# A change to a kernel

A Trainium2 kernel in raw Bass. Each change is traced through the code before it is run; then its result is given, and at the end why.

## The inputs

From the reference program:

~~~python
D_MODEL = 1024
BATCH = 1
SEQ = 512
DEPTH = 2
GRID_W = 64
CTX_LEN = 256
N_EVEN = (DEPTH + 1) // 2
N_ODD = DEPTH // 2
EPS = 1e-6
ML_HEADS = 4
ML_DK = 64
ML_DV = 128
ML_CHUNK = 64
SC_WIDTH = D_MODEL // 2
CONV_K = 3
HYB_SIZES = (ML_HEADS * ML_DK, ML_HEADS * ML_DK, ML_HEADS * ML_DV, ML_HEADS * ML_DV, 4 * ML_HEADS, SC_WIDTH, SC_WIDTH, SC_WIDTH)
HYB_IN = sum(HYB_SIZES)
HYB_OUT = ML_HEADS * ML_DV + SC_WIDTH
ATT_HEADS = 16
KV_HEADS = 4
HEAD_DIM = 64
ATT_IN = (ATT_HEADS + 2 * KV_HEADS) * HEAD_DIM
Q_BLOCK = 128
ROPE_THETA = 10000.0
MLP_HIDDEN = 4 * D_MODEL
DEPTH_2 = 1
CHUNK = 64
N_MEM = 256
SB_HEADS = 8
SB_HEAD_DIM = 64
SB_WIDTH = SB_HEADS * SB_HEAD_DIM
SB_BLOCK = 128
CONV_CH = 256
CONV_WIDTH = 31
SSM_CH = 256
SSM_GROUP = 16
SSM_GROUPS = SSM_CH // SSM_GROUP
SSM_STATE = 64
MIX_WIDTH = SB_WIDTH + CONV_CH + SSM_CH
IN_PROJ = 3 * SB_WIDTH + 2 * CONV_CH + SSM_CH
XA_HEADS = 4
XA_HEAD_DIM = D_MODEL // XA_HEADS
XA_WIDTH = XA_HEADS * XA_HEAD_DIM
def setup_inputs(seed=0):
    out = dict(first_inputs(seed))
    for name, value in second_inputs(seed + 1).items():
        if name != "x":
            out[name + "_2"] = value
    return out
def setup_inputs(seed=0):
    import zlib
    import numpy as np
    out = dict(_drawn_inputs(seed))
    spreads = {}
    factors = {'mlstm_norm_g': 6.261,
     'q_norm_g': 8.0,
     'k_norm_g': 8.0,
     'norm_mix_g_2': 6.666,
     'sb_q_norm_g_2': 8.0,
     'sb_k_norm_g_2': 8.0,
     'conv_dw_b_2': 7.826,
     'conv_ln_g_2': 8.0,
     'conv_ln_b_2': 8.0,
     'ssm_lam_re_2': 8.0,
     'ssm_lam_im_2': 3.111,
     'ssm_log_dt_2': 4.075,
     'ssm_b_re_2': 4.426,
     'ssm_b_im_2': 4.128,
     'ssm_c_re_2': 4.698,
     'ssm_c_im_2': 4.089,
     'branch_norm_g_2': 7.237,
     'norm_xa_g_2': 8.0,
     'norm_mem_g_2': 8.0,
     'xa_q_norm_g_2': 8.0,
     'xa_k_norm_g_2': 8.0,
     'norm_ffn_g_2': 8.0}
    for name, (base, spread) in spreads.items():
        noise = np.random.default_rng([zlib.crc32(name.encode()), seed]).standard_normal(out[name].shape)
        drawn = base * np.exp(spread * noise) if base else spread * noise
        out[name] = __import__('jax').numpy.asarray(drawn.astype(out[name].dtype))
    for name, factor in factors.items():
        out[name] = (out[name] * factor).astype(out[name].dtype)
    return out
~~~

## The kernel

This version passes the check below. Parts that the changes do not touch are left out, as marked.

~~~python
from contextlib import ExitStack
import numpy as np
import concourse.bass as bass
from concourse import mybir
F32 = mybir.dt.float32
F32R = mybir.dt.float32r
ALU = mybir.AluOpType
ACT = mybir.ActivationFunctionType
AX = mybir.AxisListType
P = 128
D = 1024
KC = D // P
NCTX = 256
NX = 512
NT = NCTX + NX
# ... lines 16 to 22 left out
SB_HEADS = 8
CONV_W = 31
FFN_GROUPS = (8, 8, 6)
RING = 4
AHEAD = 3
# ... lines 28 to 36 left out
C_ONE, C_ID, C_BLK, C_MF, C_MB, C_TRI, C_NEG, C_MS = range(8)
# ... lines 38 to 40 left out
    at, numbers = 0, {}
# ... lines 42 to 51 left out
ACT_ONCE = {n: i + 1 for i, n in enumerate(("ada_row0", "ada_row1", "ada_row2", "rho_rows", "k_tok", "cols_read", "row_exp", "mask_set", "sel_set", "v_high", "att_fixed", "lag_out"))}
PE_ONCE = {n: i + 1 for i, n in enumerate(("k_turn", "row_cols", "lag_sums"))}
PLAN = []
# ... lines 55 to 68 left out
PLAN = _plan()
def first(kind, nth=0):
    at = [i for i, (k, _) in enumerate(PLAN) if k == kind]
# ... lines 72 to 74 left out
T_OUT2 = first("out2")
# ... lines 76 to 78 left out
T_POWERS = T_U2 - 5
LAST_TILE = len(PLAN)
def block_program(nc, wstream, adastream, xin, mem, cvec, pcols, consts, ropes, ssm, small, out):
    stack = ExitStack()
    with stack:
        sems = {}
        def S(name):
            if name not in sems:
                sems[name] = stack.enter_context(nc.semaphore(name))
            return sems[name]
        base = nc.sbuf_base + (-nc.sbuf_base) % 64
        at = [base]
        def sb(name, shape, dt=F32, offset=None):
            size = 4 * int(np.prod(shape[1:]))
            if offset is None:
                offset = at[0]
                at[0] += size + (-size) % 32
            assert offset + size <= nc.sbuf_usable_end, (name, offset, size)
            return nc.alloc_sbuf_tensor_at(name, shape, dt, offset=offset)
        X = sb("X", [P, KC, NT])
        ha_at = at[0]
# ... lines 100 to 118 left out
        EPSC = sb("EPSC", [P, 2])
        arena = at[0]
# ... lines 121 to 138 left out
        PS = nc.alloc_psum_tensor("PS", [P, 8, 512], F32)
        def const(i, rows=P, cols=P):
            return CST[0:rows, i, 0:cols]
# ... lines 142 to 169 left out
        per = {"T": 16, "A": 8, "V": 8}
# ... lines 171 to 206 left out
        REC = tiny("REC", [P, 2, ML_HEADS])
# ... lines 208 to 243 left out
        PROBS = [(XR[:, 2 * i:2 * i + 2, 0:256], XR[:, 4 + 2 * i:6 + 2 * i, 0:256], X[:, 4 + 2 * i:6 + 2 * i, 0:256])
# ... lines 245 to 273 left out
        QS = sb("QS", [P, 4, NX], offset=arena + 16384)
        KS = sb("KS", [P, 4, NX], offset=arena + 24576)
        VS = sb("VS", [P, 4, NX], offset=arena + 32768)
# ... lines 277 to 283 left out
        CH = sb("CH", [P, 2, NX + 32], offset=arena + 49152)
        YS = sb("YS", [P, 2, NX], offset=arena + 45056)
        SQ2 = sb("SQ2", [P, 2, NX], offset=arena + 53504)
# ... lines 287 to 293 stand in the diff
        CP = sb("CP", [P, 2, KC, P], offset=ha_at + 16384)
        SSM = sb("SSM", [P, 4, KC, 32], offset=arena + 68864)
        PW = sb("PW", [P, 2, KC, 32], offset=ada_at + 6144)
        KER = sb("KER", [P, 2, P], offset=ada_at + 6144)
        LAG = sb("LAG", [P, KC, P], offset=ha_at + 32768)
        U4 = sb("U4", [P, KC, P], offset=ha_at + 45056)
        PX = sb("PX", [P, 2, KC, 64], offset=arena + 67840)
        DTM = sb("DTM", [P, 2, NX], offset=ha_at + 24576)
        IN = sb("IN", [P, 2, NX], offset=ha_at + 28672)
# ... lines 303 to 327 left out
        class Head:
            def __init__(self, name, jobs, sq, hr, ht):
                self.name, self.jobs, self.sq, self.hr, self.ht = name, jobs, sq, hr, ht
                self.first_square = [sum(len(j[1]) for j in jobs[:i]) for i in range(len(jobs) + 1)]
        jobs2 = [(i, [((QS if i < 4 else KS)[:, i % 4, :], PC["qs8"] if i < 4 else PC["sbkg"])], NX, C_BLK, HEAD_DIM)
                 for i in range(8)]
        jobs2 += [(10 + 2 * h, [(KM[:, 2 * h + i, :], PC["xkg"] + i) for i in range(2)], NCTX, C_ONE, 256) for h in range(4)]
        HEADS2 = Head("hm", jobs2, SQ2, HR2, HT2)
        HEADS3 = Head("hq", [(1 + 2 * h, [(XQ[:, 2 * h + i, :], PC["xqg"] + i) for i in range(2)], NX, C_ONE, 256)
                             for h in range(4)], SQ3, HR3, HT3)
# ... lines 338 to 344 stand in the diff
        WITH_STATE = [n < N_ML - 2 for n in range(N_ML)]
        DONE = [n for n in range(N_ML) if SECOND[n]]
        CONV_ORDER = [2, 3, 0, 1]
# ... lines 348 to 361 left out
        def _(sp):
# ... lines 363 to 398 left out
            def stretch(t, end):
                if (end - t) // 16 > 0:
                    with sp.Fori(0, (end - t) // 16) as q:
                        for j in range(16):
                            weights(t + j, q)
                    t += (end - t) // 16 * 16
                for j in range(t, end):
                    weights(j)
# ... lines 407 to 435 left out
            stretch(T_OUT1 + 8, T_POWERS - 2)
            sp.wait_ge(S("turns_ready"), 1)
            load(SSM[:, :, :, :], ssm, "side_in")
            stretch(T_POWERS - 2, T_OUT2 + 2)
            sp.wait_ge(S("tile_done"), T_OUT2)
            by_group = U4[:, :, :].rearrange("p (g q) n -> p q g n", q=4)
# ... lines 442 to 453 stand in the diff
                    sp.wait_ge(S("y_read"), g)
                for q in range(4):
# ... lines 456 to 462 stand in the diff
            sp.wait_ge(S("out_done"), 16 * KC)
        @block.gpsimd
        def _(pool):
            def low(t, q=0):
                pool.wait_ge(S("w_hi"), q * 4 + t + 1)
                for half in (slice(0, TILE // 2), slice(TILE // 2, TILE)):
# ... lines 469 to 471 left out
            def lows(t, end):
                if (end - t) // 4 > 0:
                    with pool.Fori(0, (end - t) // 4) as q:
                        for j in range(4):
                            low(t + j, q)
                    t += (end - t) // 4 * 4
                for j in range(t, end):
                    low(j)
            lows(0, 25 + AHEAD)
            pool.wait_ge(S("act_once"), ACT_ONCE["cols_read"])
# ... lines 482 to 490 left out
            for j, i in enumerate(CONV_ORDER):
                pool.wait_ge(S("conv_hi"), j + 1)
                pool.tensor_tensor(HB[:, i, 1, :], CO[:, i, :], HB[:, i, 0, :].bitcast(F32),
                                   ALU.subtract).then_inc(S("conv_lo"), 1)
            lows(25 + AHEAD, T_OUT1 + AHEAD)
            def head_low(j):
# ... lines 497 to 499 left out
                pool.tensor_tensor(lo, HJOBS[j][2], hi.bitcast(F32), ALU.subtract).then_inc(S("hn_low"), 1)
            head_low(6)
            for g in range(6 * ATT_HEADS):
# ... lines 503 to 505 left out
                high, rest, full = PROBS[g % 3]
                pool.tensor_tensor(rest, full, high.bitcast(F32), ALU.subtract).then_inc(S("att_prob"), 1)
            lows(T_OUT1 + AHEAD, T_TURNS)
            linked = [0]
            def link(ins):
                linked[0] += 1
                ins.then_inc(S("pool_link"), 1)
                pool.wait_ge(S("pool_link"), linked[0])
# ... lines 514 to 574 left out
            for n in range(4):
                now = into_state(3 - n)
                power_products(*before, *now, R_LR, R_AI)
                low(T_POWERS + 2 + 2 * n)
                a = power_sums(*now)
                link(a)
# ... lines 581 to 587 stand in the diff
            pool.tensor_copy(before[0], SSM[:, 2])
            link(tt(before[1], ZERO[:, 0:1].unsqueeze(2).to_broadcast([P, KC, 32]), SSM[:, 3], ALU.subtract))
            for n in range(1, 4):
                now = out_of_state(n)
                power_products(*before, *now, R_LR, R_AI)
# ... lines 593 to 599 stand in the diff
            def ada_rows(g):
                chunk = range(g * ADA_ROWS, (g + 1) * ADA_ROWS)
                for group in sorted({early_group(i) for i in chunk}):
                    pe.wait_ge(S(f"early_in{group}"), 64)
                for k in range(KC):
                    for j, i in enumerate(chunk):
# ... lines 606 to 608 left out
            def ada_columns(g):
                pe.wait_ge(S("act_once"), ACT_ONCE[f"ada_row{g}"])
# ... lines 611 to 757 left out
            def row_turns():
# ... lines 759 to 763 left out
                pe.wait_ge(S("act_once"), ACT_ONCE["rho_rows"])
# ... lines 765 to 771 left out
            def mlstm():
# ... lines 773 to 800 left out
                def sums(n):
# ... lines 802 to 881 left out
            def mix0_ready(k):
# ... lines 883 to 888 left out
                else:
                    pe.wait_ge(S("conv_lo"), CONV_ORDER.index(k - 4) + 1)
# ... lines 891 to 920 left out
            pe.wait_ge(S("act_once"), ACT_ONCE["att_fixed"])
# ... lines 922 to 950 left out
            def att_values(g):
                n, kb = g // 6, g % 6
                kv = kv_of(n)
                high, rest, _ = PROBS[g % 3]
# ... lines 955 to 1010 left out
            def conv_point(m):
                pe.wait_ge(S("cv_act"), 1)
                pe.wait_ge(S("cv_var_read"), 1)
                if m:
                    pe.wait_ge(S("cv_out"), 1)
                for c in range(2):
                    mm = pe.matmul(PS[:, 6, :], SMALL[:, c * 256 + m * P:c * 256 + (m + 1) * P], CY[:, c, :],
                                   start=(c == 0), stop=(c == 1))
                mm.then_inc(S("cv_point"), 1)
# ... lines 1020 to 1022 left out
            for i in range(SLOTS2):
# ... lines 1024 to 1032 left out
                    t += 4
                for j, job in enumerate(HEADS2.jobs[:-1]):
                    if job[0] == i - 1:
# ... lines 1036 to 1055 stand in the diff
                            mm = pe.matmul(PS[32 * q:32 * q + 32, 7, g * P:(g + 1) * P], SSM[:, part, 4 * g + q, :],
                                           CP[:, part, 4 * g + q, :], start=(part == 0), stop=(part == 1))
                mm.then_inc(S("pe_once"), 1)
            def state_out(g):
# ... lines 1060 to 1066 stand in the diff
                    c, o = 4 * g + q, q * P
                    pe.matmul(PS[:, 7, o:o + P], LAG[:, c, :], U4[:, c, :], start=True, stop=True)
                    for part in range(2):
                        mm = pe.matmul(PS[:, 7, o + 1:o + P], CP[:, part, c, :], XX[:, part, o:o + P - 1], start=False,
                                       stop=True, skip_group_check=True)
                mm.then_inc(S("y_done"), 1)
            for g in range(4):
                pe.wait_ge(S("powers"), 1)
                pe.wait_ge(S("hm_scaled"), len(HEADS2.jobs) - 1)
                if g >= 2:
                    pe.wait_ge(S("bt_ready"), g - 1)
                for i in range(4):
                    c, part = 4 * (g % 2) + i, g // 2
                    mm = pe.transpose(PS[:, 4 + g % 2, i * P:(i + 1) * P], X[:, c, part * P:(part + 1) * P], const(C_ID))
# ... lines 1081 to 1130 stand in the diff
                pe.matmul(PS[:, MIX_BANK[g], :], const(C_ONE), SQM[:, k % 2, :], start=MIX_FIRST[k],
                          stop=MIX_LAST[k]).then_inc(S("mix_sum"), 1)
            pe.wait_ge(S("bu_read"), 2)
# ... lines 1134 to 1141 left out
            pe.wait_ge(S("sb_weights"), 4 * SB_HEADS)
            pe.wait_ge(S("sb_out"), 4)
# ... lines 1144 to 1147 left out
            def mix_ready(m):
# ... lines 1149 to 1152 left out
                pe.wait_ge(S("mix_lo"), MIX_ORDER.index(m) + 1)
# ... lines 1154 to 1222 left out
        def _(act):
            def high(t, q=0):
                if isinstance(q, int) and q * per["T"] + t >= LAST_TILE:
                    return
                act.wait_ge(S(f"w_in{t % RAW_RING}"), q * (per["T"] * 16 // RAW_RING) + 16 * (t // RAW_RING + 1))
                if t >= RING or not isinstance(q, int):
                    act.wait_ge(S("tile_done"), q * per["T"] + t - RING + 1)
                act.activation(HL[:, t % RING, 0, :], RAW[:, t % RAW_RING, :], ACT.Copy).then_inc(S("w_hi"), 1)
# ... lines 1231 to 1233 left out
            def evac(t, regions, dst, func=ACT.Copy, scale=1.0, sem="free_A"):
# ... lines 1235 to 1238 left out
            def square(n, k, lo, hi, sem, value):
# ... lines 1240 to 1242 left out
                act.activation(SQ[:, k % 2, lo:hi], X[:, k, lo:hi], ACT.Square).then_inc(S("norm_sq"), 1)
# ... lines 1244 to 1247 left out
            def norm_root(n, regions):
# ... lines 1249 to 1253 left out
                act.activation(r, r, ACT.Exp, scale=-0.5).then_inc(S("norm_rsqrt"), 1)
# ... lines 1255 to 1292 left out
            act.activation(prm(R_DT), pc(PC["ldt"], KC), ACT.Exp).then_inc(S("prm_act"), 1)
            act.wait_ge(S("prm_dve"), 1)
            act.activation(prm(R_MAG), prm(R_T0), ACT.Exp).then_inc(S("prm_act"), 1)
            act.wait_ge(S("prm_dve"), 2)
            act.activation(prm(R_SIN), prm(R_T1), ACT.Sin)
            act.activation(prm(R_T2), prm(R_T1), ACT.Sin, scale=0.5).then_inc(S("prm_act"), 1)
# ... lines 1299 to 1301 left out
            act.activation(CVE[:, :, :], CV[:, :, :], ACT.Exp, scale=-1.0).then_inc(S("c_exp"), 1)
# ... lines 1303 to 1305 left out
            act.activation(CB[:, :, :], PS[:, 0:4, :].rearrange("p (v b) n -> p v (b n)", v=2),
                           ACT.Copy).then_inc(S("c_rows_read"), 1)
# ... lines 1308 to 1392 left out
            def first_half(n):
                d, b = ML_STEPS[n]
                act.wait_ge(S("inverse"), n + 1)
                for h in range(ML_HEADS):
                    a = act.activation(HS[:, b, h, :], numerators()[:, h // 2, h % 2, 0:ML_DV], ACT.Copy,
                                       scale=REC[:, n % 2, h:h + 1])
# ... lines 1399 to 1454 left out
            def head_rsqrt(j):
# ... lines 1456 to 1462 left out
                act.activation(r, r, ACT.Exp, scale=-0.5).then_inc(S("hn_rsqrt"), 1)
                act.wait_ge(S("hn_rsqrt"), 3 * j + 2)
                act.activation(spans(R2[:, j % 2, 0:hi - lo]), r, ACT.Square).then_inc(S("hn_rsqrt"), 1)
            def values_high():
# ... lines 1467 to 1472 left out
                act.activation(VH[:, :, :, 0:64], VA[:, :, :].rearrange("p b (k d) -> p b k d", d=64),
                               ACT.Copy).then_inc(S("act_once"), 1)
            def fixed_keys(k):
                act.activation(H(k)[64:P, :, 0:256], const(C_ID)[64:P, 64:65].unsqueeze(1).to_broadcast([64, 2, 256]), ACT.Copy)
            def fixed_queries():
                act.activation(IDR[:, :], const(C_ID), ACT.Copy)
                act.wait_ge(S("moved"), MOVED["keys"])
                act.activation(QC[64:P, :, :], const(C_ID)[64:P, 0:1].unsqueeze(1).to_broadcast([64, 3, NX]),
                               ACT.Copy).then_inc(S("act_once"), 1)
            def head_high(j):
                act.wait_ge(S("hn_ready"), j + 1)
                act.activation(HSPLIT[j][0], HJOBS[j][2], ACT.Copy).then_inc(S("hn_high"), 1)
# ... lines 1485 to 1497 left out
                    act.sem_inc(S("free_A"), 1)
# ... lines 1499 to 1511 left out
            def att_exp(g):
                high, _, full = PROBS[g % 3]
# ... lines 1514 to 1516 left out
                act.activation(full, halves(PS[:, 4 + g % 2, :]), ACT.Exp, scale=HEAD_DIM ** -0.5).then_inc(S("att_exp"), 1)
                act.wait_ge(S("att_exp"), g + 1)
                act.activation(high, full, ACT.Copy).then_inc(S("att_ph"), 1)
            def att_high(c):
                act.wait_ge(S("att_out"), 2 * c + 2)
                act.activation(H(c)[:, 0, NCTX:NT], RC[:, :], ACT.Copy).then_inc(S("att_high"), 1)
# ... lines 1523 to 1551 left out
                act.sem_inc(S("free_A"), 1)
            def heads_rsqrt(hd, j):
# ... lines 1554 to 1558 left out
                act.wait_ge(S(hd.name + "_rsqrt"), (3 if hd is HEADS2 else 2) * j + 1)
                act.activation(hd.hr[:, j % 2, 0:n], hd.hr[:, j % 2, 0:n], ACT.Exp,
                               scale=-0.5).then_inc(S(hd.name + "_rsqrt"), 1)
# ... lines 1562 to 1566 left out
            for i in range(2):
                tile(t)
                act.activation(UU[:, i, :].rearrange("p (i j) -> p i j", i=4),
                               bank(t % 2, "x").rearrange("p (j i) -> p i j", i=4), ACT.Copy).then_inc(S("free_A"), 1)
                t += 1
            for i in range(2):
                tile(t)
                act.activation(HT2[:, i, :], bank(t % 2, "x"), ACT.Exp, scale=-1.0).then_inc(S("free_A"), 1)
# ... lines 1575 to 1606 left out
            act.wait_ge(S("hm_scaled"), len(HEADS2.jobs) - 1)
            rsqrt([(HT2[:, 0, :], PS[:, 6, :])], 256, "cv_rsqrt")
            act.wait_ge(S("cv_rsqrt"), 1)
            act.activation(HT2[:, 0, :], HT2[:, 0, :], ACT.Exp, scale=-0.5).then_inc(S("cv_rsqrt"), 1)
# ... lines 1611 to 1617 left out
            for c in range(2):
                a = act.activation(CH[:, c, 0:NX], CY[:, c, :], ACT.Exp, scale=-1.0)
            a.then_inc(S("cv_exp"), 1)
            t += 8
            for g in range(4):
# ... lines 1623 to 1659 stand in the diff
                if 2 <= k < 6:
                    act.wait_ge(S("sb_out"), k - 1)
                if k >= 6:
# ... lines 1663 to 1666 left out
            def mix_root(g):
                act.wait_ge(S("mix_sum"), (2, 6, 8)[g])
                act.activation(RSG[:, g, :], PS[:, MIX_BANK[g], :], ACT.Ln, scale=1.0 / MIX_DIM[g],
                               bias=EPSC[:, 0:1]).then_inc(S("mix_rsqrt"), 1)
                act.wait_ge(S("mix_rsqrt"), 3 * g + 1)
                act.activation(RSG[:, g, :], RSG[:, g, :], ACT.Exp, scale=-0.5).then_inc(S("mix_rsqrt"), 1)
                act.wait_ge(S("mix_rsqrt"), 3 * g + 2)
                act.activation(NTM[:, g, :], RSG[:, g, :], ACT.Square).then_inc(S("mix_rsqrt"), 1)
            def mix_high(k):
                act.wait_ge(S("mix_scaled"), k + 1)
                act.activation(H(MIX_ORDER[k])[:, 0, NCTX:NT], TB[:, k % 4, :], ACT.Copy).then_inc(S("mix_hi"), 1)
            def gate(c):
                act.wait_ge(S("clamped"), CLAMPS + c + 1)
                act.activation(GT[:, c, :], GT[:, c, :], ACT.Exp, scale=-1.0).then_inc(S("glu_exp"), 1)
                act.wait_ge(S("glu_exp"), 3 * c + 1)
                act.activation(GR[:, c, :], GT[:, c, :], ACT.Ln, bias=1.0).then_inc(S("glu_exp"), 1)
                act.wait_ge(S("glu_exp"), 3 * c + 2)
# ... lines 1684 to 1690 stand in the diff
            mix_high(0)
            mix_high(1)
            mix_root(1)
# ... lines 1694 to 1717 left out
            def xa_turned(n):
# ... lines 1719 to 1722 left out
                act.activation(XT[:, h % 2, :, b * P:(b + 1) * P], PS[:, 2 + n % 2, 0:NCTX].rearrange("p (k q) -> p k q", k=2),
                               ACT.Copy).then_inc(S("xa_turned"), 1)
            def xa_high(h):
                act.wait_ge(S("xa_values"), h + 1)
                for dc in range(2):
                    act.activation(H(2 * h + dc)[:, 0, NCTX:NT], PS[:, 4 + 2 * (h % 2) + dc, :],
                                   ACT.Copy).then_inc(S("xa_high"), 1)
            for n in range(16 + 3):
                if n < 16:
# ... lines 1732 to 1734 left out
                    act.activation(XP[:, n % 2, :], PS[:, n % 2, 0:NCTX], ACT.Exp, scale=256 ** -0.5,
                                   bias=SM2[:, 1, n:n + 1], accum_out=SM2[:, 2, n:n + 1]).then_inc(S("xa_exp"), 1)
# ... lines 1737 to 1752 left out
            def group(t, q, n, before):
                for j in range(n):
# ... lines 1755 to 1759 left out
                    act.activation(T1[:, j % 2, x], src, ACT.Exp, scale=-1.0).then_inc(S("free_A"), 1)
                    tile(t + 2 * j + 1, q)
                    act.wait_ge(S("ffn_mid"), q * 8 + before + j + 1)
                    act.activation(HID[:, j, 0, x], VB[:, j % 2, x], ACT.Copy).then_inc(S("hid_hi"), 1)
# ... lines 1764 to 1770 left out
        def _(dve):
            linked = [0]
            def link(ins):
                linked[0] += 1
                ins.then_inc(S("dve_link"), 1)
                dve.wait_ge(S("dve_link"), linked[0])
# ... lines 1777 to 1798 left out
            def norm_root(n, regions):
# ... lines 1800 to 1805 left out
                dve.scalar_tensor_tensor(r, t, 3.0 * D, r, ALU.subtract, ALU.mult).then_inc(S("norm_root"), 1)
# ... lines 1807 to 1815 left out
            def norm_low(n, k, regions, bias):
                dve.wait_ge(S("norm_hi"), of_norm(n, "hi", k + 1))
                for r in regions:
                    lo, hi = REG[r]
                    high = H(k)[:, 0, lo:hi].bitcast(F32)
# ... lines 1821 to 1860 left out
            def mlp(layer, t0, regions, next_norm):
                lo, hi = span(regions)
                free0 = freed_by["V"][t0]
                def quarter(q):
                    def low(j):
                        dve.wait_ge(S("hid_v"), q * 8 + 32 * layer + j + 1)
                        dve.wait_ge(S("hid_hi"), q * 8 + 32 * layer + j + 1)
                        dve.tensor_tensor(HID[:, j, 1, lo:hi], T2[:, j % 2, lo:hi],
                                          HID[:, j, 0, lo:hi].bitcast(F32), ALU.subtract).then_inc(S("hid_ready"), 1)
# ... lines 1870 to 1954 left out
            part = [6.28125, 0.00193500518798828125]
# ... lines 1956 to 2115 left out
            def state(n):
                d, b = ML_STEPS[n]
                if WITH_STATE[n]:
                    dve.wait_ge(S("state_sums"), states_until(n + 1))
                    for c in range(2):
                        for i in range(2):
                            p, o = slice(64 * i, 64 * i + 64), slice(i * (ML_DV + 1), (i + 1) * (ML_DV + 1))
                            a = dve.scalar_tensor_tensor(STATE[d][p, c, o], STATE[d][p, c, o], RHO[p, d, c, b:b + 1],
                                                         PS[p, STATE_BANK[c], o], ALU.mult, ALU.add)
                    a.then_inc(S("state_new"), 1)
# ... lines 2126 to 2228 left out
            def head_low(j):
                dve.wait_ge(S("hn_high"), j + 1)
                hi, lo = HSPLIT[j]
                dve.tensor_tensor(lo, HJOBS[j][2], hi.bitcast(F32), ALU.subtract).then_inc(S("hn_low"), 1)
            va, vl = (v[:, :, :].rearrange("p b (k d) -> p b k d", d=64) for v in (VA, VL))
            dve.wait_ge(S("act_once"), ACT_ONCE["v_high"])
            dve.tensor_tensor(vl, va, VH[:, :, :, 0:64].bitcast(F32), ALU.subtract).then_inc(S("dve_once"), 1)
# ... lines 2236 to 2243 left out
            dve.wait_ge(S("act_once"), ACT_ONCE["att_fixed"])
            def att_max(n, b):
# ... lines 2246 to 2249 left out
                dve.reduce_max(SM[:, u:u + 1], src, AX.X).then_inc(S("att_max"), 1)
# ... lines 2251 to 2263 left out
            def att_low(c):
                dve.wait_ge(S("att_high"), c + 1)
                dve.tensor_tensor(H(c)[:, 1, NCTX:NT], RC[:, :], H(c)[:, 0, NCTX:NT].bitcast(F32),
                                  ALU.subtract).then_inc(S("att_low"), 1)
# ... lines 2268 to 2381 left out
            dve.tensor_tensor(CY[:, :, :], CY[:, :, :], CH[:, :, 0:NX], ALU.mult).then_inc(S("cv_act"), 1)
            dve.wait_ge(S("cv_act"), 1)
            value_copies(1)
            t = T_OUT2
            def mark(ins):
                linked[0] += 1
                ins.then_inc(S("dve_link"), 1)
# ... lines 2389 to 2403 stand in the diff
                    o = slice(c * P, (c + 1) * P)
                    for i in range(2):
                        a = mark(dve.tensor_tensor_scan(ZZ[:, i, o], mag, IN[:, i, o], 0.0, ALU.mult, ALU.add))
                done(a)
            def turn_out(g):
                if g:
                    dve.wait_ge(S("y_done"), g)
                dve.tensor_tensor(DTM[:, :, :], ZZ[:, :, :], table(TS_, g), ALU.mult)
                link(dve.tensor_tensor(XX[:, :, :], ZZ[:, :, :], table(TC, g), ALU.mult))
                dve.tensor_tensor(XX[:, 0, :], XX[:, 0, :], DTM[:, 1, :], ALU.subtract)
                dve.tensor_tensor(XX[:, 1, :], XX[:, 1, :], DTM[:, 0, :], ALU.add).then_inc(S("states"), 1)
                dve.wait_ge(S("states"), g + 1)
            def state_y(g):
                dve.wait_ge(S("moved"), MOVED["y"][g])
                half = [x.rearrange("p (a n) -> p a n", n=NCTX) for x in (YS[:, g, :], UU[:, g, :])]
                dve.scalar_tensor_tensor(half[0], half[1], pc(PC["ssd"] + g), X[:, 4 + 2 * g:6 + 2 * g, 0:NCTX], ALU.mult,
                                         ALU.add).then_inc(S("y_read"), 1)
# ... lines 2421 to 2443 stand in the diff
                link(dve.scalar_tensor_tensor(NTM[:, g, :], PS[:, MIX_BANK[g], :], n * EPS, NTM[:, g, :], ALU.add, ALU.mult))
                link(dve.scalar_tensor_tensor(RSG[:, g, :], NTM[:, g, :], 3.0 * n, RSG[:, g, :], ALU.subtract, ALU.mult))
            def mix_scale(k):
# ... lines 2447 to 2451 left out
            def mix_low(k):
                m = MIX_ORDER[k]
                dve.wait_ge(S("mix_hi"), k + 1)
                dve.tensor_tensor(H(m)[:, 1, NCTX:NT], TB[:, k % 4, :], H(m)[:, 0, NCTX:NT].bitcast(F32),
                                  ALU.subtract).then_inc(S("mix_lo"), 1)
# ... lines 2457 to 2523 left out
            def xa_low(h):
                for dc in range(2):
                    k = 2 * h + dc
                    dve.wait_ge(S("xa_high"), k + 1)
                    dve.tensor_tensor(H(k)[:, 1, NCTX:NT], PS[:, 4 + 2 * (h % 2) + dc, :],
                                      H(k)[:, 0, NCTX:NT].bitcast(F32), ALU.subtract).then_inc(S("xa_low"), 1)
# ... lines 2530 to 2545 left out
            def group(t, q, n, before):
                def low(j):
                    dve.wait_ge(S("hid_hi"), q * 8 + 64 + before + j + 1)
                    dve.tensor_tensor(HID[:, j, 1, x], VB[:, j % 2, x], HID[:, j, 0, x].bitcast(F32),
                                      ALU.subtract).then_inc(S("hid_ready"), 1)
# ... lines 2551 to 2594 left out
    for row, j in zip((0, 32, 64, 96), (0, 2, 1, 3)):
# ... lines 2596 to 2619 left out
    at = 0
# ... lines 2621 to 2643 left out
    for at, name in ((PC["qg"], "q_norm_g"), (PC["kg"], "k_norm_g"), (PC["sbqg"], "sb_q_norm_g_2"), (PC["sbkg"], "sb_k_norm_g_2")):
        put(at, np.concatenate([x[name][0]] * 2)[:, None])
    for at, name in ((PC["mixg"], "norm_mix_g_2"), (PC["dwb"], "conv_dw_b_2"), (PC["lng"], "conv_ln_g_2"),
                     (PC["lnb"], "conv_ln_b_2"), (PC["brg"], "branch_norm_g_2"), (PC["xag"], "norm_xa_g_2"),
                     (PC["memg"], "norm_mem_g_2"), (PC["xqg"], "xa_q_norm_g_2"), (PC["xkg"], "xa_k_norm_g_2"),
                     (PC["ffng"], "norm_ffn_g_2"), (PC["lamr"], "ssm_lam_re_2"), (PC["lami"], "ssm_lam_im_2"),
                     (PC["ssd"], "ssm_d_2")):
# ... lines 2651 to 2715 left out
~~~

## The check

Each version is built for the chip and then run in the instruction-level simulator with its race detector on. The run must end, and the outputs must be finite and agree with the reference within bounds. A version can fail by a data race, a semaphore race, a deadlock, NaN or inf, wrong values, a read of memory that it has not written, or a refusal by the build. The simulator fills memory that was never written with NaN and refuses most reads of bytes that still belong to an earlier tile. The race detector takes semaphore waits and drains, with what follows from them, as order. Queue order serves between TensorE's matmuls and transposes, except in the row-tile case below; on another engine it does not order a compute instruction's write after an earlier compute instruction's read, whatever the distance. It also counts as data races, when nothing orders them, two engines on one PSUM bank and 32-partition quadrant, reads included; two matmuls from different row tiles of one tiling mode into one bank and quadrant; and two Pool instructions in which different Q7 cores both read or both write the same 16 partitions, the cores being counted from each operand's start partition. A wait on an engine's compute instruction covers its earlier compute instructions. Most reads of SBUF or PSUM bytes last written under another tensor's name are refused, padding included.

## Change 1, to the kernel above

~~~diff
--- before.py
+++ after.py
@@ -287,7 +287,7 @@
         HR2 = sb("HR2", [P, 2, NX], offset=arena + 57600)
         HT2 = sb("HT2", [P, 2, NX], offset=arena + 61696)
         AB = sb("AB", [P, 2, 1280], offset=arena + 53504)
-        SPB = sb("SPB", [P, 1280], offset=arena + 63744)
+        WT = [sb("WT0", [P, 1280], offset=arena + 63744), sb("WT1", [P, 1280], offset=ha_at)]
         TC = sb("TC", [P, KC, P], offset=cb_at)
         TS_ = sb("TS_", [P, KC, P], offset=cb_at + 4096)
         BT = sb("BT", [P, 2, KC, P], offset=ha_at + 8192)
@@ -338,7 +338,14 @@
         SM2 = sb("SM2", [P, 4, 16], offset=prm_at)
         SB_OFF = [0, 512, 896, 1152]
         SLOTS2 = 19
-        STATE_IN, LAGS, STATE_OUT, STATE_Y = [0, 1], 2, [4, 6], 6
+        SB_PAIRS = SB_HEADS // 2
+        SB_BANK, SB_COL = [(0, 1), (2, 3), (4, 4), (5, 5)], [(0, 0), (0, 0), (0, 256), (0, 128)]
+        def sb_bank(a, i, lo, hi=NX):
+            return PS[:, SB_BANK[i][a], SB_COL[i][a] + lo - i * P:SB_COL[i][a] + hi - i * P]
+        SB_MASKS = [(0, 3), (1, 3), (0, 2), (1, 2), (0, 1), (0, 0), (1, 1), (1, 0)]
+        def sb_part(i, j=None):
+            lo = (i if j is None else j) * P
+            return slice(SB_OFF[i] + lo - i * P, SB_OFF[i] + NX - i * P)
         ML_STEPS = [(0, 0), (1, 1), (0, 1), (1, 0), (0, 2), (1, 5), (0, 3), (1, 4), (0, 4), (1, 3), (0, 5), (1, 2)]
         N_ML = len(ML_STEPS)
         SECOND = [any(b == ML_STEPS[i][1] for i in range(n)) for n, (_, b) in enumerate(ML_STEPS)]
@@ -442,12 +449,13 @@
             for q in range(4):
                 for i in range(4):
                     move(by_group[32 * i:32 * i + 32, q], UU[32 * q:32 * q + 32, :, i * P:(i + 1) * P], "moved")
-            stretch(T_OUT2 + 2, T_OUT2 + RING + 1)
+            stretch(T_OUT2 + 2, T_OUT2 + 3)
             sp.wait_ge(S("act_once"), ACT_ONCE["lag_out"])
             by_group = LAG[:, :, :].rearrange("p (g q) n -> p q g n", q=4)
             for q in range(4):
                 for i in range(4):
                     move(by_group[32 * i:32 * i + 32, q, :, 32 * i:P], KER[32 * q:32 * q + 32, :, 0:P - 32 * i], "moved")
+            stretch(T_OUT2 + 3, T_OUT2 + 4)
             for g in range(2):
                 sp.wait_ge(S("y_out"), g + 1)
                 if g:
@@ -456,7 +464,7 @@
                     for i in range(4):
                         move(X[32 * q:32 * q + 32, 4 + 2 * g + i // 2, i % 2 * P:(i % 2 + 1) * P],
                              X[32 * i:32 * i + 32, 2 * g + q // 2, q % 2 * P:(q % 2 + 1) * P], "moved")
-            stretch(T_OUT2 + RING + 1, LAST_TILE)
+            stretch(T_OUT2 + 4, LAST_TILE)
             for m in range(KC):
                 sp.wait_ge(S("x_new"), of_norm("2c", "x_new", m + 1))
                 sp.dma_start(out[:, m, :], X[:, m, NCTX:NT]).then_inc(S("out_done"), 16)
@@ -581,7 +589,7 @@
                 low(T_POWERS + 3 + 2 * n)
                 before = now
             pool.sem_inc(S("powers"), 1)
-            lows(T_POWERS + 10, T_OUT2 + AHEAD)
+            lows(T_POWERS + 10, T_OUT2)
             pool.wait_ge(S("tile_done"), T_OUT2)
             pool.memset(LAG[:, :, :], 0.0)
             before = out_of_state(0)
@@ -593,7 +601,7 @@
                 link(power_sums(*now, conjugate=True))
                 before = now
             pool.sem_inc(S("powers"), 1)
-            lows(T_OUT2 + AHEAD, LAST_TILE)
+            lows(T_OUT2, LAST_TILE)
         @block.tensor
         def _(pe):
             seen = {}
@@ -1036,20 +1044,23 @@
                         head_sums(HEADS2, j)
                 if i == 16:
                     conv_sum(0)
-            def state_in(g):
-                if g == 0:
+            def state_in(u):
+                if u == 0:
                     pe.wait_ge(S("bt_ready"), 4)
+                    pe.wait_ge(S("hm_scaled"), len(HEADS2.jobs))
                     pe.wait_ge(S("moved"), MOVED["u4"])
                 else:
-                    pe.wait_ge(S("bu_read"), g)
+                    pe.wait_ge(S("bu_read"), u)
+                if u == 2:
+                    pe.wait_ge(S("act_once"), ACT_ONCE["lag_out"])
                 for part in range(2):
-                    for c in range(4):
-                        mm = pe.matmul(PS[:, 4 + part, c * P:(c + 1) * P], BT[:, part, 4 * g + c, :], U4[:, 4 * g + c, :],
-                                       start=True, stop=True)
+                    for c in range(2):
+                        o = (2 * part + c) * P
+                        mm = pe.matmul(PS[:, 7, o:o + P], BT[:, part, 2 * u + c, :], U4[:, 2 * u + c, :], start=True, stop=True)
                 mm.then_inc(S("bu_done"), 1)
             def lag_products():
                 pe.wait_ge(S("powers"), 2)
-                pe.wait_ge(S("hm_scaled"), len(HEADS2.jobs))
+                pe.wait_ge(S("bu_read"), 2)
                 for g in range(2):
                     for part in range(2):
                         for q in range(4):
@@ -1060,7 +1071,7 @@
                 pe.wait_ge(S("states"), g + 1)
                 if g == 0:
                     pe.wait_ge(S("moved"), MOVED["lags"])
-                    pe.wait_ge(S("act_once"), ACT_ONCE["lag_out"])
+                    pe.wait_ge(S("bu_read"), 4)
                 else:
                     pe.wait_ge(S("y_out"), g)
                 for q in range(4):
@@ -1081,50 +1092,63 @@
                 mm.then_inc(S("bt_done"), 1)
             pe.wait_ge(S("side_in"), 32)
             conv_point(0)
-            def stick(h):
-                p, c = slice(64 * (h % 2), 64 * (h % 2) + 64), h // 2
-                if h == 0:
-                    pe.wait_ge(S("hm_scaled"), 8)
+            def logits(c):
+                if c == 0:
+                    pe.wait_ge(S("hm_scaled"), len(HEADS2.jobs))
+                    pe.wait_ge(S("bt_ready"), 4)
                     pe.wait_ge(S("free_V"), freed_by["V"][T_OUT2])
                     pe.wait_ge(S("free_A"), freed_by["A"][T_OUT2])
                 for i in (3, 2, 1, 0):
-                    if h:
-                        pe.wait_ge(S("sb_weights"), 4 * h - i)
-                    lo = i * P
-                    pe.matmul(PS[:, i, lo:NX], KS[p, c, lo:lo + P], QS[p, c, lo:NX], start=True, stop=True)
+                    if c:
+                        pe.wait_ge(S("sb_weights"), 8 * c - i)
+                    for a in range(2):
+                        p, lo = slice(64 * a, 64 * a + 64), i * P
+                        pe.matmul(sb_bank(a, i, lo), KS[p, c, lo:lo + P], QS[p, c, lo:NX], start=(a == 0 or i < 2),
+                                  stop=True, skip_group_check=True)
+                for a, i in SB_MASKS:
+                    pe.matmul(sb_bank(a, i, i * P, (i + 1) * P), const(C_ID), const(C_MS), start=False, stop=True,
+                              skip_group_check=True).then_inc(S("sb_logits"), 1)
+            def later(c, a):
                 for i in (3, 2, 1, 0):
-                    pe.matmul(PS[:, i, i * P:(i + 1) * P], const(C_ID), const(C_MS), start=False, stop=True,
-                              skip_group_check=True).then_inc(S("sb_logits"), 1)
-                if h in STATE_IN:
-                    state_in(STATE_IN.index(h))
-                if h == 0:
-                    conv_point(1)
-                else:
-                    values(h - 1)
+                    pe.wait_ge(S("sb_softplus"), 8 * c + 4 * a + 4 - i)
+                    for j in range(i, 4):
+                        mm = pe.matmul(sb_bank(a, i, j * P), const(C_TRI if j == i else C_NEG), AB[:, a, sb_part(j)],
+                                       start=False, stop=True, skip_group_check=True)
+                    mm.then_inc(S("sb_args"), 1)
+            def values(c):
+                if c:
+                    pe.wait_ge(S("sb_out"), c)
+                pe.wait_ge(S("sb_weights"), 8 * c + 8)
                 for i in (3, 2, 1, 0):
-                    pe.wait_ge(S("sb_softplus"), 4 * h + 4 - i)
-                    for j in range(i, 4):
-                        mm = pe.matmul(PS[:, i, j * P:NX], const(C_TRI if j == i else C_NEG),
-                                       SPB[:, SB_OFF[j]:SB_OFF[j] + NX - j * P], start=False, stop=True,
-                                       skip_group_check=True)
-                    mm.then_inc(S("sb_args"), 1)
-                if h == LAGS:
-                    lag_products()
-                if h in STATE_OUT:
-                    state_out(STATE_OUT.index(h))
-            def values(h):
-                p = slice(64 * (h % 2), 64 * (h % 2) + 64)
-                if h % 2 == 0 and h:
-                    pe.wait_ge(S("sb_out"), h // 2)
-                for i in (3, 2, 1, 0):
-                    pe.wait_ge(S("sb_weights"), 4 * h + 4 - i)
-                    mm = pe.matmul(PS[p, 6, i * P:NX], VS[:, i, h * 64:h * 64 + 64],
-                                   AB[:, h % 2, SB_OFF[i]:SB_OFF[i] + NX - i * P], start=(i == 3), stop=(i == 0),
-                                   skip_group_check=True)
+                    for a in range(2):
+                        h = 2 * c + a
+                        mm = pe.matmul(PS[64 * a:64 * a + 64, 6, i * P:NX], VS[:, i, h * 64:h * 64 + 64],
+                                       WT[a][:, sb_part(i)], start=(i == 3), stop=(i == 0), skip_group_check=True)
                 mm.then_inc(S("sb_summed"), 1)
-            for h in range(SB_HEADS):
-                stick(h)
-            values(SB_HEADS - 1)
+            logits(0)
+            conv_point(1)
+            state_in(0)
+            later(0, 0)
+            later(0, 1)
+            state_in(1)
+            logits(1)
+            values(0)
+            lag_products()
+            later(1, 0)
+            later(1, 1)
+            state_in(2)
+            logits(2)
+            values(1)
+            state_in(3)
+            later(2, 0)
+            later(2, 1)
+            state_out(0)
+            logits(3)
+            values(2)
+            state_out(1)
+            later(3, 0)
+            later(3, 1)
+            values(3)
             def mix_sum(k):
                 g = MIX_GROUP[k]
                 pe.wait_ge(S("mix_square"), k + 1)
@@ -1623,37 +1647,48 @@
                 act.wait_ge(S("bt_done"), g + 1)
                 act.activation(BT[:, g // 2, 4 * (g % 2):4 * (g % 2) + 4, :],
                                PS[:, 4 + g % 2, :].rearrange("p (c n) -> p c n", n=P), ACT.Copy).then_inc(S("bt_ready"), 1)
-            for h in range(SB_HEADS):
-                ab = AB[:, h % 2]
-                if h >= 2:
-                    act.wait_ge(S("sb_summed"), h - 1)
-                if h == 0:
-                    act.wait_ge(S("hm_scaled"), len(HEADS2.jobs))
-                    act.wait_ge(S("cv_act"), 1)
+            def sb_abs(c, n):
+                a, i = SB_MASKS[n]
+                act.wait_ge(S("sb_logits"), 8 * c + (2 if n < 2 else 4 if n < 4 else n + 1))
+                return act.activation(AB[:, a, sb_part(i)], sb_bank(a, i, i * P), ACT.Abs)
+            def sb_ln(c, a):
+                act.wait_ge(S("sb_abs"), 2 * c + a + 1)
+                act.activation(AB[:, a], AB[:, a], ACT.Exp, scale=-1.0).then_inc(S("sb_ln"), 1)
+                act.wait_ge(S("sb_ln"), 4 * c + 2 * a + 1)
+                act.activation(AB[:, a], AB[:, a], ACT.Ln, bias=1.0).then_inc(S("sb_ln"), 1)
+            def sb_weights(c, a):
                 for i in (3, 2, 1, 0):
-                    act.wait_ge(S("sb_logits"), 4 * h + 4 - i)
-                    a = act.activation(ab[:, SB_OFF[i]:SB_OFF[i] + NX - i * P], PS[:, i, i * P:NX], ACT.Abs)
+                    act.wait_ge(S("sb_args"), 8 * c + 4 * a + 4 - i)
+                    act.activation(WT[a][:, sb_part(i)], sb_bank(a, i, i * P), ACT.Exp).then_inc(S("sb_weights"), 1)
+            def state_copy(g):
+                act.wait_ge(S("y_done"), g + 1)
+                act.activation(X[:, 2 * g:2 * g + 2, 0:NCTX], PS[:, 7, :].rearrange("p (a n) -> p a n", n=NCTX),
+                               ACT.Copy).then_inc(S("y_out"), 1)
+            act.wait_ge(S("hm_scaled"), len(HEADS2.jobs))
+            act.wait_ge(S("cv_act"), 1)
+            for c in range(SB_PAIRS):
+                for n in range(6):
+                    a = sb_abs(c, n)
                 a.then_inc(S("sb_abs"), 1)
-                act.wait_ge(S("sb_abs"), h + 1)
-                act.activation(ab, ab, ACT.Exp, scale=-1.0).then_inc(S("sb_ln"), 1)
-                act.wait_ge(S("sb_ln"), 2 * h + 1)
-                act.activation(ab, ab, ACT.Ln, bias=1.0).then_inc(S("sb_ln"), 1)
-                if h == 0:
-                    for k in range(AHEAD):
-                        high(t + k)
-                for i in (3, 2, 1, 0):
-                    act.wait_ge(S("sb_args"), 4 * h + 4 - i)
-                    act.activation(ab[:, SB_OFF[i]:SB_OFF[i] + NX - i * P], PS[:, i, i * P:NX],
-                                   ACT.Exp).then_inc(S("sb_weights"), 1)
-                if h == LAGS:
+                sb_ln(c, 0)
+                for n in range(6, 8):
+                    a = sb_abs(c, n)
+                a.then_inc(S("sb_abs"), 1)
+                sb_ln(c, 1)
+                if c:
+                    act.wait_ge(S("sb_summed"), c)
+                sb_weights(c, 0)
+                if c == 1:
                     act.wait_ge(S("pe_once"), PE_ONCE["lag_sums"])
                     act.activation(KER[:, :, :], PS[:, 7, 0:2 * P].rearrange("p (g n) -> p g n", n=P),
                                    ACT.Copy).then_inc(S("act_once"), 1)
-                if h in STATE_OUT:
-                    g = STATE_OUT.index(h)
-                    act.wait_ge(S("y_done"), g + 1)
-                    act.activation(X[:, 2 * g:2 * g + 2, 0:NCTX], PS[:, 7, :].rearrange("p (a n) -> p a n", n=NCTX),
-                                   ACT.Copy).then_inc(S("y_out"), 1)
+                if c == 3:
+                    state_copy(1)
+                sb_weights(c, 1)
+                if c == 2:
+                    state_copy(0)
+                if c < AHEAD:
+                    high(t + c)
             def mix_square(k):
                 if k == 0:
                     act.wait_ge(S("cv_out"), 2)
@@ -1684,7 +1719,7 @@
                 act.activation(GR[:, c, :], GR[:, c, :], ACT.Exp, scale=-1.0).then_inc(S("glu_exp"), 1)
             for k in range(4):
                 mix_square(k)
-            act.wait_ge(S("sb_summed"), SB_HEADS)
+            act.wait_ge(S("sb_summed"), SB_PAIRS)
             mix_root(0)
             mix_square(4)
             mix_square(5)
@@ -2389,15 +2424,17 @@
                 return linked[0]
             def done(n):
                 dve.wait_ge(S("dve_link"), n)
-            def table(x, g):
-                return x[:, 4 * g:4 * g + 4, :].rearrange("p c n -> p (c n)").unsqueeze(1).to_broadcast([P, 2, NX])
-            def turn_in(g):
-                dve.wait_ge(S("bu_done"), g + 1)
-                dve.tensor_tensor(DTM[:, :, :], PS[:, 4:6, :], table(TS_, g), ALU.mult)
-                link(dve.tensor_tensor(IN[:, :, :], PS[:, 4:6, :], table(TC, g), ALU.mult))
+            def table(x, g, n=4):
+                return x[:, n * g:n * g + n, :].rearrange("p c n -> p (c n)").unsqueeze(1).to_broadcast([P, 2, n * P])
+            def turn_in(u):
+                dve.wait_ge(S("bu_done"), u + 1)
+                o = slice(u % 2 * 2 * P, u % 2 * 2 * P + 2 * P)
+                sums = PS[:, 7, :].rearrange("p (b n) -> p b n", b=2)
+                dve.tensor_tensor(DTM[:, :, o], sums, table(TS_, u, 2), ALU.mult)
+                link(dve.tensor_tensor(IN[:, :, o], sums, table(TC, u, 2), ALU.mult))
                 dve.sem_inc(S("bu_read"), 1)
-                dve.tensor_tensor(IN[:, 0], IN[:, 0], DTM[:, 1, :], ALU.add)
-                link(dve.tensor_tensor(IN[:, 1], IN[:, 1], DTM[:, 0, :], ALU.subtract))
+                dve.tensor_tensor(IN[:, 0, o], IN[:, 0, o], DTM[:, 1, o], ALU.add)
+                link(dve.tensor_tensor(IN[:, 1, o], IN[:, 1, o], DTM[:, 0, o], ALU.subtract))
             def state(g):
                 for c in range(4):
                     mag = prm(R_M4, 4 * g + c).to_broadcast([P, P])
@@ -2421,23 +2458,37 @@
             dve.wait_ge(S("turns_ready"), 1)
             conv_copy(0)
             conv_copy(1)
-            for h in range(SB_HEADS):
-                if h:
-                    dve.wait_ge(S("sb_args"), 4 * h)
+            def softplus(c, a):
+                dve.wait_ge(S("sb_ln"), 4 * c + 2 * a + 2)
+                if a:
+                    dve.wait_ge(S("sb_weights"), 8 * c + 2)
                 for i in (3, 2, 1, 0):
-                    dve.wait_ge(S("sb_ln"), 2 * h + 2)
-                    o = slice(SB_OFF[i], SB_OFF[i] + NX - i * P)
-                    dve.scalar_tensor_tensor(SPB[:, o], PS[:, i, i * P:NX], 0.0, AB[:, h % 2, o], ALU.max,
+                    dve.scalar_tensor_tensor(AB[:, a, sb_part(i)], sb_bank(a, i, i * P), 0.0, AB[:, a, sb_part(i)], ALU.max,
                                              ALU.add).then_inc(S("sb_softplus"), 1)
-                if h % 2 == 0 and h:
-                    dve.wait_ge(S("sb_summed"), h)
-                    dve.tensor_copy(QS[:, h // 2 - 1, :], PS[:, 6, :]).then_inc(S("sb_out"), 1)
-                if h < 6:
-                    (turn_in, state, turn_out)[h % 3](h // 3)
-                if h == STATE_Y:
-                    state_y(0)
-            dve.wait_ge(S("sb_summed"), SB_HEADS)
-            dve.tensor_copy(QS[:, 3, :], PS[:, 6, :]).then_inc(S("sb_out"), 1)
+            def pair_out(c):
+                dve.wait_ge(S("sb_summed"), c + 1)
+                dve.tensor_copy(QS[:, c, :], PS[:, 6, :]).then_inc(S("sb_out"), 1)
+            softplus(0, 0)
+            softplus(0, 1)
+            turn_in(0)
+            turn_in(1)
+            softplus(1, 0)
+            pair_out(0)
+            softplus(1, 1)
+            state(0)
+            turn_out(0)
+            turn_in(2)
+            softplus(2, 0)
+            pair_out(1)
+            softplus(2, 1)
+            turn_in(3)
+            state(1)
+            turn_out(1)
+            softplus(3, 0)
+            pair_out(2)
+            softplus(3, 1)
+            state_y(0)
+            pair_out(3)
             def mix_root(g):
                 n = MIX_DIM[g]
                 dve.wait_ge(S("mix_rsqrt"), 3 * g + 3)
~~~

### Trace

1. Hunks.
- `SPB` becomes `WT0` (arena+63744) and `WT1` (ha_at), 5120 bytes each.
- New `SB_BANK`, `SB_COL`, `sb_bank`, `SB_MASKS`, `sb_part`.
- SP: weight loads regrouped around `lag_out` and the y moves.
- Pool: `lows(T_OUT2...)` moves after the second `powers`.
- PE: `state_in` runs four times into bank 7; `lag_products` waits `bu_read` 2; `state_out(0)` waits `bu_read` 4; `stick` splits into `logits`, `later`, `values` per pair on banks 0-5 and 6.
- ACT: `sb_abs`, `sb_ln`, `sb_weights`, `state_copy`; `high(t + c)` after each pair; `sb_summed` 4.
- DVE: `turn_in` by halves; `softplus` in place in `AB`; `pair_out`.

2. Bank layout. i=0: banks 0 and 1, columns 0:512. i=1: banks 2 and 3, 0:384. i=2: bank 4, 0:256 and 256:512. i=3: bank 5, 0:128 and 128:256. All lie in range. `sb_part(3)` is 1152:1280, inside 1280.

3. Written-bits. In banks 4 and 5, `start=(a == 0 or i < 2)` gives start to a=0 only. a=0 clears the bank's bits on all four quadrants, and a=1 overwrites disjoint columns. The Trainium skill (PSUM) names this idiom as correct. Masks and `later` then accumulate. In `values`, i=3 starts on columns 384:512 and each half owns two quadrants, so the values are right.

4. Row tiles. `pe.matmul(sb_bank(a, i, lo), KS[p, c, lo:lo + P], QS[p, c, lo:NX], ...)` has `p = slice(64 * a, 64 * a + 64)`. The contraction is 64 rows, and the row tile follows the operands' start partition: row 0 for a=0, row 64 for a=1. Both write 128 partitions. Do the two share a bank? For c=0, i=3: a=0 writes bank 5, 0:128, and the next instruction, a=1, writes bank 5, 128:256. For i=2 both write bank 4. Between them stands no wait, and these matmuls carry no `then_inc`. The only wait in the loop, `sb_weights` at `8 * c - i`, precedes both and concerns the earlier pair. The Trainium skill (PSUM) states that different row tiles may not access one bank at once, that software must synchronise them, and that such writes raised the collision error. The check excludes row tiles from queue order and counts this as a race, whatever the columns. In the former code head h+1 wrote bank i only after `sb_weights` `4h - i`, which followed head h's `sb_args`, so the tiles were ordered. That ordering is gone. For i=1 and i=0 the banks differ and nothing arises. Finding: a race in `logits(0)`, at its second matmul, on every schedule.

5. Entry to `logits(0)`. Banks 4 and 5 held the transposes; `bt_ready` 4 covers the ACT copies out. Banks 0 and 1 are covered by `free_V` and `free_A`. No earlier fault stands on these lines.

6. Counts. `sb_logits` gives 8 per pair. `sb_abs` waits 2 for bank 5 (both masks), 4 for bank 4, and n+1 for n=4..7, matching `SB_MASKS`. n=0,2,4,5 are a=0 and finish in the first six, so `sb_ln(c, 0)` reads a whole `AB[:, 0]`. `sb_abs` rises 2 per pair (waits 1, 2, up to 8), `sb_ln` 4 per pair (ACT waits 1, 3, up to 15). `sb_softplus`, `sb_args` and `sb_weights` each rise 8 per pair. These agree.

7. Two engines on banks 4 and 5. `softplus(c, 0)` waits `sb_ln` 4c+2, which follows all ACT reads of banks 4 and 5 (n=0..3); the later `sb_abs` n=6,7 read banks 3 and 1. `later(c, 0)` writes bank 5 after softplus i=3. `softplus(c, 1)` waits `sb_weights` 8c+2, the ACT reads of banks 5 and 4 for a=0, which follow `sb_args`. `later(c, 1)` waits the a=1 softplus. `logits(c)` i=3 waits 8c-3, the fifth weight, covering bank 5 for both heads; i=0 waits 8c. These pairs are ordered.

8. `AB` and `WT` reuse. `sb_abs(c+1)` waits `sb_logits`, issued after `later(c, 1)` on PE, so the reads of `AB` are covered. `WT` is rewritten after `sb_summed` c. `WT1` spans ha_at to ha_at+5120, below `BT` at +8192. Its first write follows `logits(0)`, after `free_A` of `T_OUT2`. The earlier users of these bytes are in lines left out.

9. Bank 7 sequence: `state_in(0)`, `(1)`, lags, `(2)`, `(3)`, `state_out(0)`, `(1)`. The waits are `bu_read` 1, `bu_read` 2, `lag_out`, `bu_read` 3, `bu_read` 4 and `y_out` 1. `bu_read` rises after `link` on the last PSUM read. Layout: part at 256·part, c at 128·c, matching `sums` [P,2,256] and `table(.., u, 2)`. `turn_in(2)` overwrites `IN` and `DTM` after `done(a)` and the `states` wait. Each turn has its wait.

10. Cycles? `lag_products` needs `powers` 2. Pool now reaches it without lows of `T_OUT2`, which need `high` from ACT after pair 0, so Pool does not block PE. ACT at c=1 waits `sb_summed` 1 (`values(0)` precedes the lags), then `lag_sums`, which precedes `later(1, 0)`. `state_out(0)` needs `states` 1 (DVE, before `softplus(2, 0)`) and `bu_read` 4: `turn_in(3)` follows `softplus(2, 1)` and needs `state_in(3)`, issued earlier. DVE `turn_out(1)` waits `y_done` 1, which needs only those. `state_out(1)` waits `y_out` 1 from `state_copy(0)` after pair 2. ACT c=3 `state_copy(1)` follows `sb_weights(3, 0)`, whose `later(3, 0)` follows `state_out(1)`. No cycle appears among these. The ring wait inside `weights` is left out, so the SP loads cannot be traced fully.

11. Bank 6. `values(0)` follows `conv_point(1)`; its read by `conv_copy(1)` precedes `softplus(0, 0)` on DVE, which `values(0)` follows through `sb_weights` 8. The two `values` matmuls use 128 rows and different quadrants. `pair_out(c)` overwrites `QS[:, c]` after `sb_summed` c+1, beyond `logits(c)`.

12. Weighing. Counts, bits and the bank 7 chain hold. The fault of step 4 is certain and comes at the start of the new section: matmuls from row tiles 0 and 64 write bank 5, then bank 4, with no semaphore between them. The forecast is a data race reported there.

Verdict before the run: it fails with a data race (chance of passing: 10 in 100).

### Result

The version failed with a data race.

~~~text
PsumBankConflict: PSUM bank conflict (core 0): PE WRITE(PS) and the earlier PE WRITE(PS) both use PSUM bank 5, partitions 0-31, and nothing orders them: the earlier instruction is PE instruction #8741 and engine PE is only synchronized with PE instructions through #8738. PSUM collision: two Tensor Engine matmuls from different row tiles (stationary operands at SBUF partitions 0 and 64, tiling mode 64x128) write the same PSUM bank quadrant (partitions 0-127 and 0-127) without ordering. The PE array runs different row tiles of one tiling mode concurrently; on trn2 this is NRT error 1004 (PSUM_COLLISION) at 4 or more fp32 columns per matmul and silently wrong sums at 1-2 columns.
Prior Instruction I-11926 :  PE Matmult wait:S[free_A]>=110 out=[dt.float32@PS_set+2560:[[4096, 128], [1, 128]]] in=[dt.float32@QS_140_set+384:[[2048, 64], [1, 128]], dt.float32@KS_141_set+384:[[2048, 64], [1, 128]]] start_tensor_calc=True stop_tensor_calc=True tile_size=(64, 128) tile_position=(0, 0) 
Current Instruction I-11927 :  PE Matmult out=[dt.float32@PS_set+2688:[[4096, 128], [1, 128]]] in=[dt.float32@QS_140_set+131456:[[2048, 64], [1, 128]], dt.float32@KS_141_set+131456:[[2048, 64], [1, 128]]] start_tensor_calc=False stop_tensor_calc=True tile_size=(64, 128) tile_position=(64, 0) 
~~~

## Trying a fix

Step 4 found this fault: I-11926 is the matmul with `a == 0`, `i == 3` at tile position (0, 0), and I-11927 its partner at (64, 0). Both write bank 5; PE is synchronized only through #8738, before #8741. Bank 4 has the same slip.

~~~diff
--- before.py
+++ after.py
@@ -1104,6 +1104,10 @@
                     for a in range(2):
                         p, lo = slice(64 * a, 64 * a + 64), i * P
-                        pe.matmul(sb_bank(a, i, lo), KS[p, c, lo:lo + P], QS[p, c, lo:NX], start=(a == 0 or i < 2),
-                                  stop=True, skip_group_check=True)
+                        if a and i >= 2:
+                            pe.wait_ge(S("sb_half"), 2 * c + 4 - i)
+                        mm = pe.matmul(sb_bank(a, i, lo), KS[p, c, lo:lo + P], QS[p, c, lo:NX], start=(a == 0 or i < 2),
+                                       stop=True, skip_group_check=True)
+                        if a == 0 and i >= 2:
+                            mm.then_inc(S("sb_half"), 1)
                 for a, i in SB_MASKS:
                     pe.matmul(sb_bank(a, i, i * P, (i + 1) * P), const(C_ID), const(C_MS), start=False, stop=True,
~~~

The first head's matmul now raises a new semaphore in banks 5 and 4, and the second head's matmul waits for it, so the row tiles are ordered. The counts are `2 * c + 1` and `2 * c + 2`. PE waits only on work it issued earlier, so no cycle arises. One more semaphore is used. The remaining risk is a hidden second fault, likely in left-out users of the bytes of `WT1` or in the SP loads. Chance of passing: 80 in 100.

The patched version passed the check.

The pass confirms that the order added in `logits` removes the reported race and that no other fault shows in this check; the patched version was not run on a chip. The patch cures the fault with a completion wait. It orders the two heads in banks 5 and 4 and adds no wait between them in banks 0 to 3. The bank 4 wait was not tested alone. The forecast's remark on left-out lines was a guess.

## Why change 1 failed

The message and the Trainium skill (PSUM) give the deciding rule: different row tiles of one tiling mode must not write one bank and quadrant at once, disjoint columns or not, and software must order them. Before the change, a head wrote a bank only after `sb_weights` for the previous head's read of it.

By the same message a chip would fail too: error 1004 at 4 or more fp32 columns, with 128 here (not run on a chip).

The trace in hindsight. Step 4 decided it, naming the pair, bank 5 and the second matmul of `logits(0)`. Its bank 4 conflict was not reported by the run; the patched version orders that bank in the same way.

One index in step 4 is false: "head h+1 wrote bank i only after `sb_weights` `4h - i`". For head h+1 the value is 4h + 4 - i. Step 10 is also wrong to say that `y_done` 1 "needs only those": `state_out(0)` waits on `MOVED["lags"]` as well, and SP issues those moves only after `lag_out`. The patched version keeps that wait and ran to the end. Step 1 puts `high(t + c)` after each pair, but `if c < AHEAD` with `AHEAD = 3` leaves out the last of the four; nothing in the failure turns on it.

Steps 5 (`free_V`, `free_A`), 8 (earlier users of `WT1`), 10 (`weights`) and 11 (`conv_copy`) rested on left-out lines. The patched version keeps those lines unchanged, which settles these doubts for the simulator check only.

To carry over. When a change packs matmul outputs into a shared PSUM bank, compare the operands' start partitions. Matmuls from different row tiles of one tiling mode that write the same bank and quadrant must be ordered by a semaphore wait or a drain, directly or through another engine, even on disjoint columns.
